# A change to a kernel

A Trainium2 kernel in raw Bass. Each change is traced through the code before it is run; then its result is given, and at the end why.

## The inputs

From the reference program:

~~~python
D_MODEL = 1024
BATCH = 1
SEQ = 512
DEPTH = 1
CHUNK = 64
QBLK = 128
A_QBLK = CHUNK
HEAD_DIM = 64
A_HEADS = 8
A_DIM = A_HEADS * HEAD_DIM
IDX_HEADS = 8
IDX_DIM = 64
TOPK_MAX = 256
B_HEADS = 8
B_DIM = B_HEADS * HEAD_DIM
C_HEADS = 4
C_HEAD_DIM = 128
C_DIM = C_HEADS * C_HEAD_DIM
N_MEM = 256
N_BRANCH = 3
D_FF = ((8 * D_MODEL // 3 + 255) // 256) * 256
REL_BUCKETS = 32
REL_MAX_DIST = 128
EPS = 1e-6
SPLIT_SIZES = (A_DIM, A_DIM, A_DIM, IDX_HEADS * IDX_DIM, IDX_DIM, IDX_HEADS,
               B_DIM, B_DIM, B_DIM, C_DIM, N_BRANCH * D_MODEL)
N_IN = sum(SPLIT_SIZES)
DEPTH_2 = 2
N_A = DEPTH_2 // 2
N_B = DEPTH_2 - N_A
PLE_DIM = 256
ROPE_THETA = 10000.0
A_HEADS_2 = 4
A_DQK = 128
A_DV = 256
A_QK = A_HEADS_2 * A_DQK
A_VW = A_HEADS_2 * A_DV
A_CONV = 4
A_CHUNK = 64
A_COLS = 2 * A_QK + 3 * A_VW + 2 * A_HEADS_2
B_KV_HEADS = 4
B_HD = 128
DILATED_GROUPS = ((128, 1), (512, 4), (2048, 16))
B_GROUPS = len(DILATED_GROUPS)
B_QW = B_GROUPS * B_KV_HEADS * B_HD
def setup_inputs(seed=0):
    out = dict(first_inputs(seed))
    for name, value in second_inputs(seed + 1).items():
        if name != "x":
            out[name + "_2"] = value
    return out
def setup_inputs(seed=0):
    import zlib
    import numpy as np
    out = dict(_drawn_inputs(seed))
    spreads = {}
    factors = {'b_gate': 8.0,
     'g_mem': 8.0,
     'g_mix_post': 3.319,
     'g_ffn_pre': 3.147,
     'g_ffn_post': 4.719,
     'hnorm_a_2': 3.598,
     'norm_kv_2': 8.0,
     'knorm_2': 8.0,
     'norm_b_2': 8.0,
     'qnorm_b_2': 8.0,
     'ple_norm_2': 7.307}
    for name, (base, spread) in spreads.items():
        noise = np.random.default_rng([zlib.crc32(name.encode()), seed]).standard_normal(out[name].shape)
        drawn = base * np.exp(spread * noise) if base else spread * noise
        out[name] = __import__('jax').numpy.asarray(drawn.astype(out[name].dtype))
    for name, factor in factors.items():
        out[name] = (out[name] * factor).astype(out[name].dtype)
    return out
~~~

## The kernel

This version passes the check below. Parts that the changes do not touch are left out, as marked.

~~~python
from contextlib import ExitStack
import math
import numpy as np
import concourse.bass as bass
from concourse import mybir
F32 = mybir.dt.float32
F32R = mybir.dt.float32r
ALU = mybir.AluOpType
ACT = mybir.ActivationFunctionType
AX_X = mybir.AxisListType.X
ds = bass.ds
P = 128
S = 512
NT = S // P
D = 1024
KD = D // P
# ... lines 17 to 22 left out
EPS = 1e-6
# ... lines 24 to 30 left out
STAGES = [("mk", 2), ("mv", 2), ("cq", 2), ("ik", 1), ("iq", 2), ("aqk", 4), ("av", 2), ("bqk", 4),
          ("bv", 2), ("gate", 24), ("wout", 4), ("ffn_in", NF), ("ffn_out", NF // 2),
          ("gt2", 1), ("qk2", 4), ("v2", 4), ("o2", 4), ("z2", 4), ("wout2", 4), ("pp0", 1), ("pg0", 4),
          ("kv3", 4), ("q3", 6), ("z3", 2), ("wout3", 2), ("pp1", 1), ("pg1", 4)]
WHOLE = ("wout", "ffn_out", "pp0", "pp1")
SHARES = {"wout": (0, 1), "ffn_out": (0, 1), "pp0": (1, 1), "pp1": (1, 1), "gt2": (0, 1), "o2": (8, 0), "z2": (8, 8), "kv3": (2, 6), "q3": (0, 12), "pg0": (8, 0),
          "pg1": (8, 0), "wout2": (0, 8), "wout3": (0, 8)}
BASE, EV_A, EV_V, COUNT = {}, {}, {}, dict(STAGES)
def _number_stages():
    g = a = v = 0
    for name, n in STAGES:
        BASE[name], EV_A[name], EV_V[name] = g, a, v
        da, dv = SHARES.get(name, (n, n))
# ... lines 44 to 56 stand in the diff
PIECES = {"post": 2, "fpost": 2, "g0": 2, "kv3": 2, "g1": 2}
WIDE = {"v2": 2, "o2": 2, "z2": 2, "wout2": 2, "pg0": 2, "kv3": 2, "q3": 3, "wout3": 2, "pg1": 2}
GROUPS = {**{n: 1 for n in WHOLE}, **WIDE}
GROUP_NO = {}
_n = 0
# ... lines 62 to 65 left out
V_GAIN = {n: 8 * i for i, n in enumerate(["x", "mem", "ffn", "a2", "kv3", "b3", "g0", "g1"])}
V_BGATE, V_CONV, V_HEAD, V_ROWS = 64, 88, 120, 128
SQ = {n: i for i, n in enumerate(["ident", "ntri", "nones", "bmask", "mmask", "adm"])}
# ... lines 69 to 115 left out
def over_slabs(eng, stage, body, first=0, count=None, unroll=2):
# ... lines 117 to 128 left out
def _program(nc, A, ctx):
# ... lines 130 to 133 left out
    def arena(name, kib, words, dtype=F32, parts=P):
        return place(name, ARENA + kib, words, dtype, parts)
# ... lines 136 to 170 left out
    head_ss = small("head_ss", 16)
    head_ms = small("head_ms", 16)
    head_rs = small("head_rs", 16)
    top8 = small("top8", 24)
    def const(name):
        return sq[:, SQ[name] * P:(SQ[name] + 1) * P]
    ROW = NT * D
# ... lines 178 to 217 left out
    o2, z2 = arena("o2", 33, ROW), arena("z2", 49, ROW)
    conv = [arena(f"conv{a}", 65 + 2 * a, S) for a in range(2)]
    convsig = [arena(f"convsig{a}", 69 + 2 * a, S) for a in range(2)]
    decay = [arena("decay0", 65, PACK), place("decay1", 80, PACK)]
# ... lines 222 to 228 stand in the diff
    k3, v3 = arena("k3", 16, NT * HALF), arena("v3", 24, NT * HALF)
    k3T, z3T = arena("k3T", 32, 4 * S), arena("z3T", 40, 4 * S)
    q3 = [arena(f"q3{g}", 48 + 8 * g, NT * HALF) for g in range(3)]
    q3T = arena("q3T", 0, 12 * S)
# ... lines 233 to 241 left out
    banks = ctx.enter_context(nc.psum_tensor("banks", [P, 8, 512], F32))
# ... lines 243 to 246 left out
    ld_onehot, bias_out, ld_bias, ld_gain, ld_p = (sem(n) for n in ("ld_onehot", "bias_out", "ld_bias", "ld_gain", "ld_p"))
# ... lines 248 to 252 left out
    t_done, t_hi, t_lo = sem("transposed"), sem("transposed_hi"), sem("transposed_lo")
# ... lines 254 to 270 left out
    m_abs, m_rows, m_colT, m_cols = (sem(n) for n in ("gate_rows_ln", "gate_rows", "gate_cols_T", "gate_cols"))
    m_s, m_e, m_em, m_w, m_out, m_h, m_ss, m_ms, m_rs, m_y = (sem(n) for n in (
# ... lines 273 to 296 left out
    def _(sp):
        for t in range(2):
            sp.dma_start(mem_rows[:, t * D:(t + 1) * D], A["mem"][t * P:(t + 1) * P, :]).then_inc(ld_mem[t], 16)
        sp.dma_start(sq[:], A["c_sq"]).then_inc(ld_const, 16)
        def load(stage, pieces, first=0, count=None, unroll=2):
            def body(i, s, j):
# ... lines 303 to 305 left out
                for dst, src in pieces(slot, s, j):
                    sp.dma_start(dst, src).then_inc(slab_in[slot], 16)
            over_slabs(sp, stage, body, first, count, unroll)
        def columns(w, c0, rows=D, width=256):
            kt = rows // P
            def pieces(slot, s, j):
                dst = slot_of(raw, slot, kt * width).rearrange("p (k c) -> p k c", k=kt)
# ... lines 313 to 315 left out
        def load_wide(stage, w):
            per = COUNT[stage] // WIDE[stage]
            for s in range(COUNT[stage]):
                g = BASE[stage] + s
                c, row = s // per, s % per * HALF
                dst = slot_of(raw, g % 2).rearrange("p (k c) -> p k c", k=4)
# ... lines 322 to 329 left out
        def index_pieces(slot, s, j):
            dst = slot_of(raw, slot).rearrange("p (k c) -> p k c", k=KD)
# ... lines 332 to 340 left out
        for rows, v in ((slice(V_CONV, V_CONV + 16), A["conv_a_2"][0:2]), (slice(V_CONV + 16, V_HEAD), A["conv_a_2"][2:4])):
            sp.dma_start(vec_rows[rows, :], v.rearrange("j (k p) -> (j k) p", p=P)).then_inc(ld_vec, 16)
        sp.dma_start(vec_rows[V_HEAD:V_ROWS, :], A["hnorm_a_2"].rearrange("(k p) -> k p", p=P)).then_inc(ld_vec, 16)
# ... lines 344 to 365 left out
        def ffn_pieces(slot, s, j):
            dst = slot_of(raw, slot).rearrange("p (b k c) -> p b k c", b=2, k=KD)
# ... lines 368 to 370 left out
        def gate_pieces(slot, s, j):
            dst = slot_of(raw, slot, KD * P).rearrange("p (k c) -> p k c", k=KD)
# ... lines 373 to 394 left out
    def _(pool):
        pool.memset(half_neg[:], -0.5).then_inc(raw_init, 1)
        def split_lo(g0, g1):
            def one(g, slot):
                pool.wait_ge(hi_made, g + 1)
                pool.tensor_tensor(slot_of(w_lo, slot), slot_of(raw, slot), slot_of(w_hi, slot).bitcast(F32),
                                   ALU.subtract).then_inc(lo_made, 1)
            n = g1 - g0
            if n >= 4:
                with pool.Fori(0, n // 2) as i:
                    for s in range(2):
                        one(g0 + s + 2 * i, (g0 + s) % 2)
                if n % 2:
                    one(g1 - 1, (g1 - 1) % 2)
            else:
                for g in range(g0, g1):
                    one(g, g % 2)
        def lo_quarter(g, quarter):
            c = slice((g % 2) * SLAB + quarter * SLAB // 4, (g % 2) * SLAB + (quarter + 1) * SLAB // 4)
            pool.wait_ge(hi_made, g + 1)
            ins = pool.tensor_tensor(w_lo[:, c], raw[:, c], w_hi[:, c].bitcast(F32), ALU.subtract)
            if quarter == 3:
                ins.then_inc(lo_made, 1)
# ... lines 418 to 436 left out
        pool.wait_ge(n_xs, SCALED["mem"] + 2)
# ... lines 438 to 443 left out
        for u in range(32):
# ... lines 445 to 448 left out
            pool.tensor_tensor(offset[u % 2][:, 0:n], bias[:, h * S:(h + 1) * S][:, 0:n][:, ::-1], masks[:, ROW_AT[t]:ROW_AT[t] + n],
                               ALU.add).then_inc(offset_made, 1)
# ... lines 451 to 454 left out
        for h in range(8):
            pool.wait_ge(st_a, h + 1)
            keep_causal(stick_a[h % 3], st_am, True)
            if 2 <= h < 6:
                lo_quarter(BASE["gate"] + 1, h - 2)
        split_lo(BASE["gate"] + 2, BASE["ffn_in"] + 1)
        roots_of_tiles("post", "ffn")
        split_lo(BASE["ffn_in"] + 1, BASE["gt2"] + 1)
        roots_of_tiles("fpost", "a2")
        split_lo(BASE["gt2"] + 1, BASE["wout2"] + 1)
        def head_root(h):
            pool.wait_ge(m_ms, h + 1)
            pool.tensor_tensor(head_rs[:, 4 * h:4 * h + 4], head_ms[:, 4 * h:4 * h + 4], half_neg[:, 0:4], ALU.pow).then_inc(m_rs, 1)
        for h in range(4):
            pool.wait_ge(m_e, h + 1)
# ... lines 470 to 478 stand in the diff
        def rope_root(n):
            pool.wait_ge(rp_ms, n + 1)
            pool.tensor_tensor(head_rs[:, 0:16], head_ms[:, 0:16], half_neg[:, 0:16], ALU.pow).then_inc(rp_rs, 1)
        split_lo(BASE["kv3"] + 1, BASE["kv3"] + 4)
        rope_root(0)
        split_lo(BASE["q3"], BASE["q3"] + 4)
        rope_root(1)
        split_lo(BASE["q3"] + 4, BASE["q3"] + 6)
        rope_root(2)
        split_lo(BASE["z3"], BASE["z3"] + 2)
        rope_root(3)
        split_lo(BASE["z3"] + 2, BASE["wout3"] + 2)
        for step in range(16):
# ... lines 492 to 496 left out
            pool.tensor_tensor(buf[:, S:S + n], buf[:, S:S + n], buf[:, 2 * S:2 * S + n], ALU.add).then_inc(w_sum, 1)
            pool.wait_ge(w_sum, 2 * step + 1)
            pool.tensor_tensor(buf[:, S + n - n0:S + n], buf[:, S + n - n0:S + n], buf[:, 0:n0], ALU.add).then_inc(w_sum, 1)
        split_lo(BASE["wout3"] + 2, BASE["pp1"] + 1)
        root("g1")
        split_lo(BASE["pp1"] + 1, SLABS)
    @block.tensor
    def _(pe):
# ... lines 505 to 508 left out
            mm(out, l_hi, r_lo, False, False)
            return mm(out, l_lo, r_hi, False, stop)
        def transposes(name, rows, tiles, tok_tiles=NT, first=0):
            scaled = SCALED.get(name)
            for k in range(first, first + tiles):
# ... lines 514 to 525 stand in the diff
            for ev, table, share in ((ev_a, EV_A, 0), (ev_v, EV_V, 1)):
                if stage in WHOLE or SHARES.get(stage, (1, 1))[share] == 0:
                    pe.wait_ge(ev, table[stage])
                elif BASE[stage] + s >= 2:
                    pe.wait_ge(ev, table[stage] + j - 1)
            pe.wait_ge(lo_made, g + 1)
            return slot
        def transposed_ahead(name, rows, tok_tiles=NT, begun=False):
            def ready(k):
                if k == 0 and not begun:
                    transposes(name, rows, 4, tok_tiles)
                pe.wait_ge(t_lo, TR[name] + k + 1)
                if k + 4 < KD:
                    transposes(name, rows, 1, tok_tiles, k + 4)
            return ready
        def rows_of(buf):
            return lambda t: buf[:, t * D:(t + 1) * D]
# ... lines 543 to 548 left out
        def gemm_T(stage, x_hi, x_lo, kt=KD, tok=S, first=0, count=None, after=None):
            def body(i, s, j, ready=None):
                slot = wait_slab(stage, i, s, j)
                hi = slot_of(w_hi, slot).rearrange("p (k c) -> p k c", k=kt)
                lo = slot_of(w_lo, slot).rearrange("p (k c) -> p k c", k=kt)
# ... lines 554 to 561 left out
        def gemm_wide(stage, c, x_hi, x_lo, half, kt=KD, ready=None, bank_free=None, between=None):
            per = kt // 4
            for s in range(per):
                g = BASE[stage] + per * c + s
                pe.wait_ge(lo_made, g + 1)
                hi, lo = (slot_of(w, g % 2).rearrange("p (k c) -> p k c", k=4) for w in (w_hi, w_lo))
                if s and between is not None:
                    between()
                for t in range(NT):
                    if s == 0 and bank_free is not None:
                        bank_free(t)
                    for k in range(4 * s, 4 * s + 4):
                        if t == 0 and ready is not None:
                            ready(k)
                        at_ = slice(k * S + t * P, k * S + (t + 1) * P)
                        ins = mm3(banks[:, 4 * half + t, :], x_hi[:, at_], x_lo[:, at_], hi[:, k % 4, :], lo[:, k % 4, :], k == 0, k == kt - 1)
                    if s == per - 1 and t < NT - 1:
                        ins.then_inc(tile_done, 1)
                ins.then_inc(slab_used, 1)
# ... lines 581 to 583 left out
        def gemm_rows(stage, x_hi, x_lo, kt=KD, tok=S, width=256, first=0, count=None, after=None, between=None):
            def body(i, s, j, ready=None):
                slot = wait_slab(stage, i, s, j)
                hi = slot_of(w_hi, slot, kt * width).rearrange("p (k c) -> p k c", k=kt)
                lo = slot_of(w_lo, slot, kt * width).rearrange("p (k c) -> p k c", k=kt)
# ... lines 589 to 603 left out
        pe.transpose(banks[:, 7, 0:P], vec_rows[:], const("ident")).then_inc(col_made, 1)
# ... lines 605 to 626 left out
        def products_beside(beside, rate, step):
            for n in range(rate * step, min(rate * (step + 1), 2 * KD * len(beside))):
# ... lines 629 to 632 left out
                hi, lo = (slot_of(w, slot).rearrange("p (k c) -> p k c", k=KD) for w in (w_hi, w_lo))
# ... lines 634 to 637 left out
        pe.wait_ge(t_lo, TR["ffn"])
# ... lines 639 to 641 left out
        for step in range(16 + LAG_OUT):
# ... lines 643 to 669 left out
        for t in range(1, NT):
            for h in range(8):
# ... lines 672 to 675 left out
                rows = slice(64 * (h % 2), 64 * (h % 2) + 64)
# ... lines 677 to 684 left out
        def pair_logits(n):
            pe.wait_ge(at_neg, U_A + n)
            for m in (n, n + 1):
                h, t = head_and_tile(m)
                rows = slice(64 * (m % 2), 64 * (m % 2) + 64)
# ... lines 690 to 704 left out
        for step in range(32 + LAG_OUT):
# ... lines 706 to 714 left out
        def gate_slab(i, s):
            slot = wait_slab("gate", i, s, s + 6 * i, 6)
            hi, lo = (slot_of(w, slot, 12 * P).rearrange("p (k c) -> p k c", k=12) for w in (w_hi, w_lo))
# ... lines 718 to 725 left out
        def stick_z_mm(h):
            rows = slice(64 * (h % 2), 64 * (h % 2) + 64)
# ... lines 728 to 747 left out
        for step in range(1, 8 + 2):
# ... lines 749 to 779 left out
        def gemm_whole(stage, x_hi, x_lo, ready=None):
            n = COUNT[stage]
            for s in range(n):
                slot = wait_slab(stage, 0, s, s)
                hi, lo = (slot_of(w, slot).rearrange("p (q d) -> p q d", q=2) for w in (w_hi, w_lo))
# ... lines 785 to 797 left out
        def body_ffn(i, s, j, ready=None):
            slot = wait_slab("ffn_in", i, s, j)
            for b in range(2):
                hi, lo = (slot_of(w, slot).rearrange("p (b k c) -> p b k c", b=2, k=KD) for w in (w_hi, w_lo))
# ... lines 802 to 809 left out
        def body_gt(i, s, j, ready=None):
            slot = wait_slab("gt2", i, s, j)
            hi, lo = (slot_of(w, slot, KD * P).rearrange("p (k c) -> p k c", k=KD) for w in (w_hi, w_lo))
# ... lines 813 to 819 left out
        gemm_wide("v2", 0, h_hi, h_lo, 1)
        wait_emptied(EV_A["v2"], EV_V["v2"])
        gemm_wide("v2", 1, h_hi, h_lo, 0)
        for c in range(2):
            wait_emptied(EV_A["v2"] + 2 * (c + 1), EV_V["v2"] + 2 * (c + 1))
            gemm_wide("o2", c, h_hi, h_lo, 1 - c)
        for c in range(2):
            pe.wait_ge(ev_a, EV_A["o2"] + 4 * (c + 1))
            gemm_wide("z2", c, h_hi, h_lo, 1 - c)
        pe.wait_ge(m_rows, 2)
        pe.wait_ge(ev_v, EV_V["z2"] + 4)
        for n, row in enumerate((a_row, em_row)):
            for t in range(NT):
                ins = pe.transpose(banks[:, 6, 16 * n + 4 * t:16 * n + 4 * t + 4], row[:, t * P:(t + 1) * P], const("ident")[0:4, 0:4])
# ... lines 834 to 840 stand in the diff
                h = step
                if h:
                    pe.wait_ge(m_e, h)
                mm(banks[:, 3, :], pick[0:4, h * P:(h + 1) * P], m_row[:], True, True).then_inc(m_s, 1)
                if h:
                    pe.wait_ge(m_w, h)
                for kt in range(NT):
                    ins = mm(flat[:, TILE_AT[kt]:TILE_AT[kt] + TILE_N[kt]], qk2T[:, (4 + h) * S + kt * P:(4 + h) * S + (kt + 1) * P],
                             qk2T[:, h * S + kt * P:(h + 1) * S], kt != 3, kt in (0, 2, 3), skip_group_check=True)
# ... lines 850 to 857 stand in the diff
                    for kt in range(t + 1):
# ... lines 859 to 868 stand in the diff
            pe.wait_ge(ev_a, EV_A[gate_stage])
            pe.wait_ge(ev_v, EV_V[gate_stage])
            gemm_wide(gate_stage, 0, h_hi, h_lo, 0, ready=transposed_ahead(g_name, rows_of(xs)))
            gemm_wide(gate_stage, 1, h_hi, h_lo, 1)
        gated_addition("g0", "pg0", "pp0", pT_hi, pT_lo)
        gemm_wide("kv3", 0, h_hi, h_lo, 0, ready=transposed_ahead("kv3", rows_of(xs)))
        gemm_wide("kv3", 1, h_hi, h_lo, 1)
        def rope_transposes(group):
# ... lines 877 to 879 left out
            for h in range(4):
                for t in range(NT):
                    ins = pe.transpose(banks[:, 4 * half + h, t * P:(t + 1) * P], src[:, t * HALF + h * P:t * HALF + (h + 1) * P], const("ident"))
# ... lines 883 to 885 left out
        def rows_of_p1():
            pe.wait_ge(ev_v, EV_V["q3"] + 8)
            pe.wait_ge(ld_p, 32)
# ... lines 889 to 896 left out
        pe.wait_ge(t_lo, TR["g1"])
        rope_transposes(2)
        free = rope_copied(2)
        for s in range(COUNT["z3"]):
            g = BASE["z3"] + s
            pe.wait_ge(lo_made, g + 1)
            hi, lo = (slot_of(w, g % 2).rearrange("p (k c) -> p k c", k=KD) for w in (w_hi, w_lo))
# ... lines 904 to 921 left out
        for step in range(16 + LAG_OUT):
# ... lines 923 to 942 left out
        hi, lo = (slot_of(w, g % 2).rearrange("p (k c) -> p k c", k=4) for w in (w_hi, w_lo))
# ... lines 944 to 954 left out
    def _(act):
# ... lines 956 to 962 left out
        def split_hi(i, stage, s, unroll=2):
            if BASE[stage] + s + 1 >= SLABS:
                return
            g, slot, turn = at(BASE[stage], i, s + 1, unroll)
            act.wait_ge(slab_in[slot], 32 * (turn + 1))
            if BASE[stage] + s + 1 >= 2:
                act.wait_ge(slab_used, g - 1)
            act.activation(slot_of(w_hi, slot), slot_of(raw, slot), ACT.Copy).then_inc(hi_made, 1)
        def each_slab(stage, empty, first=0, count=None, unroll=2, split_first=True):
# ... lines 972 to 983 left out
        def to_T(dst, tok=S, scale=1.0, shift=0):
            def empty(i, s, j, slot):
                act.activation(dst[:, ds((2 * j + shift) * tok, tok)], banks[:, 2 * slot, 0:tok], ACT.Copy, scale=scale).then_inc(ev_a, 1)
            return empty
        def to_rows(dst, width, tiles=NT):
            rows = dst[:].rearrange("p (t d) -> p t d", d=width)
            def empty(i, s, j, slot):
                act.activation(rows[:, 0:tiles // 2, ds(256 * j, 256)],
                               banks[:, 2 * slot, 0:128 * tiles].rearrange("p (t c) -> p t c", c=256), ACT.Copy).then_inc(ev_a, 1)
            return empty
        def sigmoid_T(dst):
            def empty(i, s, j, slot):
                act.activation(dst[:, ds(2 * j * S, 2 * S)], flat[:, 1024 * slot:1024 * slot + 1024], ACT.Sigmoid).then_inc(ev_a, 1)
            return empty
        def sigmoid_rows(dst):
            rows = dst[:].rearrange("p (t d) -> p t d", d=D)
# ... lines 1000 to 1013 left out
        def split_group(stage, c, split_first=True):
            per = COUNT[stage] // WIDE[stage]
            for s in range(per * c, per * (c + 1)):
                if s or split_first:
                    split_hi(0, stage, s)
        def sigmoid_group(stage, c, half, dst):
            for t in range(NT):
                wait_tile(act, stage, t, c)
                act.activation(dst[:, t * D + 512 * c:t * D + 512 * c + 512], banks[:, 4 * half + t, :], ACT.Sigmoid).then_inc(ev_a, 1)
        def load_p(layer):
            act.dma_start((p_rows, p_rows2)[layer][:].rearrange("p (t d) -> p t d", t=NT), A["p_2"][layer].rearrange("(t p) d -> p t d", p=P)).then_inc(ld_p, 16)
        def transposed_hi(name, tiles, gain, dst, tok=S, first=0):
            for k in range(first, tiles):
# ... lines 1027 to 1033 stand in the diff
                           accum_out=total[:, word_of(u):word_of(u) + 1]).then_inc(at_exp, 1)
        def copy_probs(u, dst, n, tr=None):
            act.wait_ge(at_tr, u + 1)
            if u >= 2:
                act.wait_ge(at_out, u - 1)
            act.activation(dst[:, 0:n], banks[:, 6, 0:n], ACT.Copy).then_inc(at_trc, 1)
        U_C, U_A, U_D = 0, 16, 48
        for t in range(2):
            act.wait_ge(ld_mem[t], 16)
            squares("mem", t, mem_rows[:, t * D:(t + 1) * D])
        act.wait_ge(slab_in[0], 32)
        act.activation(slot_of(w_hi, 0), slot_of(raw, 0), ACT.Copy).then_inc(hi_made, 1)
        split_hi(0, "mk", 0)
# ... lines 1047 to 1071 left out
        empty_c = {("ik", 0): lambda i, s, j, slot: act.activation(ikT[:], banks[:, 2 * slot, :], ACT.Copy).then_inc(ev_a, 1),
                   ("iq", 0): to_T(iqT), ("iq", 1): to_T(iqT)}
        for step in range(16 + LAG_OUT):
# ... lines 1075 to 1079 left out
            if (step - LAG_OUT) % 4 == 3 and step >= LAG_OUT:
                h = (step - LAG_OUT) // 4
                act.wait_ge(at_out, U_C + 4 * h + 4)
                act.activation(yc_hi[:, h * S:(h + 1) * S], banks[:, 7, :], ACT.Copy).then_inc(at_hi, 1)
# ... lines 1084 to 1086 left out
        for t in range(1, NT):
            for h in range(8):
# ... lines 1089 to 1091 left out
                act.activation(relu[:, (n % 2) * S:(n % 2) * S + (t + 1) * P], banks[:, 4 + n % 4, 0:(t + 1) * P], ACT.Relu,
                               scale=0.125).then_inc(x_relu, 1)
# ... lines 1094 to 1101 left out
        for step in range(32 + LAG_OUT):
# ... lines 1103 to 1107 left out
            if (step - LAG_OUT) % 8 == 7 and step >= LAG_OUT:
                pair = (step - LAG_OUT) // 8
                act.wait_ge(at_out, U_A + 8 * pair + 8)
                act.activation(ya_hi[:, pair * S:(pair + 1) * S], banks[:, 7, :], ACT.Copy).then_inc(at_hi, 1)
# ... lines 1112 to 1115 left out
        for step in range(8 + 2):
# ... lines 1117 to 1134 left out
            if step >= 2 and step % 2 == 1:
                pair = (step - 2) // 2
                act.wait_ge(st_pv, 2 * pair + 2)
                act.activation(yb_hi[:, pair * S:(pair + 1) * S], banks[:, pair % 2, :], ACT.Copy).then_inc(st_hi, 1)
# ... lines 1139 to 1201 left out
        for c in range(2):
            split_group("v2", c)
            for t in (0, 2):
                wait_tile(act, "v2", t, c)
                act.activation(rows_v[:, t, 2 * c:2 * c + 2, 0:256], banks[:, 4 * (1 - c) + t, :].rearrange("p (h c) -> p h c", h=2),
                               ACT.Copy).then_inc(ev_a, 1)
# ... lines 1208 to 1213 left out
        act.wait_ge(slab_used, BASE["wout2"])
        load_p(0)
        act.wait_ge(m_cols, 1)
        act.activation(em_col[:], em_col[:], ACT.Exp).then_inc(m_cols, 1)
        for step in range(4 + 2):
            if step < 4:
                h = step
                act.wait_ge(m_s, 2 * h + 1)
                if h >= 2:
                    act.wait_ge(m_w, h - 1)
                for kt in range(NT):
# ... lines 1225 to 1230 stand in the diff
                    act.wait_ge(m_ss, h)
                for t in range(NT):
                    act.wait_ge(m_h, 4 * h + t + 1)
# ... lines 1234 to 1243 stand in the diff
                for t in range(NT):
                    act.wait_ge(ev_v, EV_V[out_stage] + 4 * c + t + 1)
                    square_columns(g_name, c, t)
            split_hi(0, plain_stage, 0)
            for t in range(NT):
                wait_tile(act, plain_stage, t)
                ins = act.activation(ple_proj[:, t * D:t * D + 512], banks[:, 2 * t, :], ACT.Copy)
            ins.then_inc(ev_a, 1)
            split_hi(0, gate_stage, 0)
# ... lines 1253 to 1278 left out
        def rope_copies(group):
            half = (group + 1) % 2
            for h in range(4):
                n = 4 * group + h
                dst = k3T[:, h * S:(h + 1) * S] if group == 0 else q3T[:, (n - 4) * S:(n - 3) * S]
                act.wait_ge(rp_T, n + 1)
                act.activation(dst, banks[:, 4 * half + h, :], ACT.Copy).then_inc(rp_Tc, 1)
# ... lines 1286 to 1293 left out
        for t in (0, 2):
            wait_tile(act, "kv3", t, 1)
            act.activation(v3[:, t * HALF:(t + 1) * HALF], banks[:, 4 + t, :], ACT.Copy).then_inc(ev_a, 1)
# ... lines 1297 to 1320 left out
        for step in range(16 + LAG_OUT):
# ... lines 1322 to 1324 left out
            if step < 16:
# ... lines 1326 to 1333 left out
                act.activation(rest, rest, ACT.Exp, bias=negmax[:, b + 2:b + 3], scale=-1.0, accum_out=total[:, b + 1:b + 2]).then_inc(at_exp, 1)
        gated_addition("wout3", "g1", "pg1", "pp1", 8, None)
    @block.vector
    def _(dve):
# ... lines 1338 to 1342 left out
        def each_slab(stage, empty, first=0, count=None):
# ... lines 1344 to 1348 left out
        def to_T(dst, tok=S, scale=1.0):
            def empty(i, s, j, slot):
                dve.tensor_scalar(dst[:, ds((2 * j + 1) * tok, tok)], banks[:, 2 * slot + 1, 0:tok], scale, None, ALU.mult).then_inc(ev_v, 1)
            return empty
        def to_rows(dst, width, tiles=NT):
            rows = dst[:].rearrange("p (t d) -> p t d", d=width)
# ... lines 1355 to 1366 left out
        def mean_squares(norm, tiles=NT, first=0):
# ... lines 1368 to 1370 left out
            if norm not in ("post", "ffn", "fpost", "a2"):
                dve.wait_ge(n_sq, SQUARES[norm] + (8 if norm in ("g0", "kv3", "g1") else tiles))
            link(dve.tensor_reduce(meansq[:, c], pieces, AX_X, ALU.add))
            dve.tensor_scalar(meansq[:, c], meansq[:, c], 1.0 / D, EPS, ALU.mult, ALU.add).then_inc(n_ms, 1)
# ... lines 1375 to 1378 left out
        def scaled_rows(norm, root_no, src, dst, tiles=NT):
            dve.wait_ge(n_rs, root_no)
            for t in range(tiles):
                dve.tensor_scalar(dst[:, t * D:(t + 1) * D], src[:, t * D:(t + 1) * D], root_of(norm, t), None, ALU.mult).then_inc(n_xs, 1)
        def transposed_lo(name, tiles, gain, hi, lo, tok=S, first=0):
            for k in range(first, tiles):
# ... lines 1385 to 1391 stand in the diff
            b = word_of(u)
            link(dve.reciprocal(inverse[:, b:b + 1], total[:, b:b + 1]))
            dve.tensor_scalar(buf[:, 0:n], buf[:, 0:n], inverse[:, b:b + 1], None, ALU.mult).then_inc(at_norm, 1)
        def output_lo(count, bank, hi, lo, k):
            dve.wait_ge(at_hi, count)
            dve.tensor_tensor(lo[:, k * S:(k + 1) * S], bank, hi[:, k * S:(k + 1) * S].bitcast(F32), ALU.subtract).then_inc(at_lo, 1)
# ... lines 1398 to 1400 left out
        mem_root = mean_squares("mem", 2)
        scaled_rows("mem", mem_root, mem_rows, xs_mem, 2)
# ... lines 1403 to 1418 left out
        def index_weights(i, s, j, slot):
            dve.tensor_scalar(iw_row[:], banks[0:8, 2 * slot + 1, :], 8.0 ** -0.5, None, ALU.mult).then_inc(ev_v, 1)
        empty_c = {("ik", 0): index_weights, ("iq", 0): to_T(iqT), ("iq", 1): to_T(iqT)}
        for step in range(16 + LAG_OUT):
# ... lines 1423 to 1436 left out
        to_T(aqkT, scale=0.125)(0, 0, 0, BASE["aqk"] % 2)
# ... lines 1438 to 1441 left out
        for t in range(1, NT):
            score = masks[:, ROW_AT[t]:ROW_AT[t] + (t + 1) * P]
            for h in range(8):
# ... lines 1445 to 1447 left out
                if h == 0:
                    if n == 0:
                        dve.wait_ge(iw_made, 1)
                    dve.tensor_scalar(score, r, w, None, ALU.mult).then_inc(x_acc, 1)
                else:
                    dve.wait_ge(x_acc, n)
                    dve.scalar_tensor_tensor(out=score, in0=r, scalar=w, in1=score, op0=ALU.mult, op1=ALU.add).then_inc(x_acc, 1)
# ... lines 1455 to 1488 left out
        for step in range(32 + LAG_OUT):
# ... lines 1490 to 1506 left out
        for step in range(8 + 2):
# ... lines 1508 to 1530 left out
        with dve.Fori(0, KD // 2) as i:
            for s in range(6):
# ... lines 1533 to 1535 left out
                dst = summed if branch == 0 else term
                dve.tensor_tensor(dst[:], gate[slot][:], banks[:, 2 * slot + 1, :], ALU.mult).then_inc(ev_v, 1)
                dve.wait_ge(ev_v, EV_V["gate"] + j + 1)
                if branch:
                    dve.tensor_tensor(summed[:], summed[:], term[:], ALU.add).then_inc(merge_step, 1)
                    dve.wait_ge(merge_step, 3 * ft + branch)
                if branch == 2:
                    hi, lo = merged_hi[:, ds(ft * S, S)], merged_lo[:, ds(ft * S, S)]
                    dve.tensor_copy(hi, summed[:]).then_inc(merge_step, 1)
                    dve.wait_ge(merge_step, 3 * ft + 3)
                    dve.tensor_tensor(lo, summed[:], hi.bitcast(F32), ALU.subtract).then_inc(lo_merged, 1)
                    dve.wait_ge(lo_merged, ft + 1)
        def projection(stage, post, pre, gains_loaded, tiles_before):
# ... lines 1549 to 1553 left out
            for t in range(NT):
# ... lines 1555 to 1565 left out
                dve.scalar_tensor_tensor(out=R3[:, t], in0=rows_out[:, t * D:(t + 1) * D], scalar=root_of(post, t), in1=R3[:, t],
                                         op0=ALU.mult, op1=ALU.add).then_inc(r_tile, 1)
# ... lines 1568 to 1570 left out
            for t in range(NT):
# ... lines 1572 to 1574 left out
                dve.tensor_scalar(xs[:, t * D:(t + 1) * D], R3[:, t], root_of(pre, t), None, ALU.mult).then_inc(n_xs, 1)
        projection("wout", "post", "ffn", 16, 0)
        transposed_lo("ffn", KD, V_GAIN["ffn"], h_hi, h_lo)
        def ffn_product(i, s, j, slot):
            dve.wait_ge(ev_a, EV_A["ffn_in"] + j + 1)
            dve.tensor_tensor(ff_prod[:], ff_sig[:], banks[:, 2 * slot, :], ALU.mult).then_inc(ffn_step, 1)
            dve.wait_ge(ffn_step, 2 * j + 1)
            dve.tensor_tensor(ff_prod[:], ff_prod[:], banks[:, 2 * slot + 1, :], ALU.mult).then_inc(ev_v, 1)
            dve.wait_ge(ev_v, EV_V["ffn_in"] + j + 1)
            hi, lo = f_hi[:, ds(j * S, S)], f_lo[:, ds(j * S, S)]
            dve.tensor_copy(hi, ff_prod[:]).then_inc(ffn_step, 1)
            dve.wait_ge(ffn_step, 2 * j + 2)
            dve.tensor_tensor(lo, ff_prod[:], hi.bitcast(F32), ALU.subtract).then_inc(lo_ffn, 1)
# ... lines 1588 to 1596 left out
        dve.tensor_scalar(i_row[:], gt_bank[0:4, :], gate_bias[0:4, 0:1], None, ALU.add).then_inc(ev_v, 1)
        dve.wait_ge(ev_v, EV_V["qk2"])
        dve.tensor_scalar(f_row[:], f_row[:], gate_bias[0:4, 1:2], None, ALU.add).then_inc(m_rows, 1)
        for s in range(COUNT["qk2"]):
# ... lines 1601 to 1612 left out
            for b in range(2):
# ... lines 1614 to 1618 left out
                dve.scalar_tensor_tensor(out=qk2T[:, f * S:(f + 1) * S], in0=conv[b][:], scalar=1.0 if f < 4 else 128.0 ** -0.5,
                                         in1=convsig[b][:], op0=ALU.mult, op1=ALU.mult).then_inc(ev_v if b else cv_mul, 1)
# ... lines 1621 to 1634 left out
        for c in range(2):
            for t in range(NT):
                dve.wait_ge(ev_a, EV_A["z2"] + 4 * c + t + 1)
                part = z2[:, t * D + 512 * c:t * D + 512 * c + 512]
                dve.tensor_tensor(part, banks[:, 4 * (1 - c) + t, :], part, ALU.mult).then_inc(ev_v, 1)
        dve.wait_ge(m_colT, 1)
        dve.tensor_copy(em_col[:], banks[:, 6, 16:32])
        dve.tensor_copy(a_col[:], banks[:, 6, 0:16]).then_inc(m_cols, 1)
        for step in range(4 + 2):
            if step < 4:
                h = step
                dve.wait_ge(m_em, h + 1)
                dve.wait_ge(m_s, 2 * h + 2)
# ... lines 1648 to 1653 stand in the diff
                    i4 = slice(4 * t + h, 4 * t + h + 1)
                    y = o2[:, t * D + h * 256:t * D + (h + 1) * 256]
                    dve.wait_ge(m_out, 4 * h + t + 1)
                    link(dve.tensor_scalar(den[:, i4], banks[:, 4 + t, 256:257], -1.0, em_col[:, i4], ALU.mult, ALU.max))
                    link(dve.tensor_tensor(den[:, i4], banks[:, 4 + t, 256:257], den[:, i4], ALU.max))
# ... lines 1659 to 1677 stand in the diff
                    part = R3[:, t, 512 * c:512 * c + 512]
                    wait_tile(dve, out_stage, t, c)
                    dve.tensor_tensor(part, banks[:, 4 * c + t, :], part, ALU.add).then_inc(ev_v, 1)
            dve.wait_ge(ev_v, EV_V[plain_stage])
# ... lines 1682 to 1689 left out
            for j in range(2 * NT):
# ... lines 1691 to 1693 left out
                dve.tensor_tensor(R3[:, t, c], R3[:, t, c], gates[:, t, c], ALU.add).then_inc(r_cols, 1)
# ... lines 1695 to 1709 left out
        def rope_rows(group):
            dst = k3 if group == 0 else q3[group - 1]
            half = 0 if group == 0 else (group + 1) % 2
            for t in range(NT):
# ... lines 1714 to 1722 left out
                dve.tensor_tensor(dst[:, t * HALF:(t + 1) * HALF], bank, turned[:], ALU.add).then_inc(ev_v, 1)
# ... lines 1724 to 1726 left out
            dve.tensor_scalar(head_ms[:, 0:16], head_ss[:, 0:16], 1.0 / P, EPS, ALU.mult, ALU.add).then_inc(rp_ms, 1)
# ... lines 1728 to 1741 left out
        for s in range(COUNT["z3"]):
            dve.wait_ge(ev_a, EV_A["z3"] + s + 1)
            part = z3T[:, 2 * s * S:2 * (s + 1) * S]
            dve.tensor_tensor(part, flat[:, 2048 + 1024 * s:3072 + 1024 * s], part, ALU.mult).then_inc(ev_v, 1)
        dve.wait_ge(rp_Tc, 16)
        for step in range(16 + LAG_OUT):
# ... lines 1748 to 1762 left out
            if 2 <= step <= 17:
# ... lines 1764 to 1770 left out
                dve.tensor_scalar(buf[:, S:S + n], buf[:, S:S + n], inverse[:, b:b + 1], None, ALU.mult).then_inc(at_norm, 1)
            if (step - LAG_OUT) % 4 == 3 and step >= LAG_OUT:
                h = (step - LAG_OUT) // 4
                y, hi, lo = prob_y[:], y3_hi[:, h * S:(h + 1) * S], y3_lo[:, h * S:(h + 1) * S]
                dve.wait_ge(at_out, U_D + 4 * h + 4)
                dve.tensor_tensor(y, banks[:, 7, :], z3T[:, h * S:(h + 1) * S], ALU.mult).then_inc(at_y, 1)
                dve.wait_ge(at_y, h + 1)
                link(dve.tensor_copy(hi, y))
                dve.tensor_tensor(lo, y, hi.bitcast(F32), ALU.subtract).then_inc(at_lo, 1)
# ... lines 1780 to 1811 left out
~~~

## The check

Each version is built for the chip and then run in the instruction-level simulator with its race detector on. The run must end, and the outputs must be finite and agree with the reference within bounds. A version can fail by a data race, a semaphore race, a deadlock, NaN or inf, wrong values, a read of memory that it has not written, or a refusal by the build. The simulator fills memory that was never written with NaN and refuses most reads of bytes that still belong to an earlier tile.

## Change 1, to the kernel above

~~~diff
--- before.py
+++ after.py
@@ -44,13 +44,16 @@
         g, a, v = g + n, a + da, v + dv
     return g
 SLABS = _number_stages()
-TRANSPOSES = [("vec", 0), ("mem", KD), ("x", KD), ("ffn", KD), ("a2", KD), ("p0", 2), ("y2", KD), ("g0", KD),
+TRANSPOSES = [("vec", 0), ("mem", KD), ("x", KD), ("ffn", KD), ("a2", KD), ("y2", 4), ("p0", 2), ("y2b", 4), ("g0", KD),
               ("kv3", KD), ("b3", KD), ("p1", 2), ("g1", KD)]
 TR = {}
 _n = 0
 for _name, _k in TRANSPOSES:
     TR[_name] = _n
     _n += _k
+TR["y2b"] -= 4
+def transposed_bank(name, k):
+    return {"y2": k, "p0": 4 + k, "y2b": 4 + (k - 2) % 4}.get(name, 4 + (TR[name] + k) % 4)
 NORMS = {n: i for i, n in enumerate(["mem", "x", "post", "ffn", "fpost", "a2", "g0", "kv3", "g1"])}
 SQUARES = {"mem": 0, "x": 2, "post": 6, "ffn": 6, "fpost": 14, "a2": 14, "g0": 22, "kv3": 30, "g1": 38}
 SCALED = {"mem": 0, "x": 2, "ffn": 6, "a2": 10, "g0": 14, "kv3": 18, "g1": 22}
@@ -222,7 +225,7 @@
     wts = [arena("wts0", 70, PACK), place("wts1", 85, PACK)]
     rows4 = [arena(n, 75 + 2 * i, S, parts=4) for i, n in enumerate(["i_row", "f_row", "nf_row", "a_row", "m_row", "em_row"])]
     i_row, f_row, nf_row, a_row, m_row, em_row = rows4
-    y2_hi, y2_lo = arena("y2_hi", 0, KD * S, F32R), arena("y2_lo", 16, KD * S, F32R)
+    y2_hi, y2_lo = arena("y2_hi", 0, KD * S, F32R), arena("y2_lo", 65, KD * S, F32R)
     ple_proj, ple_gate = arena("ple_proj", 33, ROW), arena("ple_gate", 49, ROW)
     p_rows = place("p_rows", 64, NT * 256)
     pT_hi, pT_lo = place("pT_hi", 68, 2 * S, F32R), place("pT_lo", 72, 2 * S, F32R)
@@ -470,9 +473,10 @@
             keep_causal(decay[h % 2], m_em, False)
             if h >= 2:
                 head_root(h - 2)
+            lo_quarter(BASE["wout2"] + 1, h)
         head_root(2)
         head_root(3)
-        split_lo(BASE["wout2"] + 1, BASE["pp0"] + 1)
+        split_lo(BASE["wout2"] + 2, BASE["pp0"] + 1)
         root("g0")
         split_lo(BASE["pp0"] + 1, BASE["kv3"] + 1)
         root("kv3")
@@ -514,12 +518,12 @@
                 n = TR[name] + k
                 if n >= 4:
                     pe.wait_ge(t_lo, n - 3)
-                if name == "y2":
+                if name in ("y2", "y2b"):
                     pe.wait_ge(m_y, k // 2 + 1)
                 for t in range(tok_tiles):
                     if k == 0 and scaled is not None:
                         pe.wait_ge(n_xs, scaled + t + 1)
-                    ins = pe.transpose(banks[:, 4 + n % 4, t * P:(t + 1) * P], rows(t)[:, k * P:(k + 1) * P], const("ident"))
+                    ins = pe.transpose(banks[:, transposed_bank(name, k), t * P:(t + 1) * P], rows(t)[:, k * P:(k + 1) * P], const("ident"))
                 ins.then_inc(t_done, 1)
         def wait_slab(stage, i, s, j, unroll=2):
             g, slot, _ = at(BASE[stage], i, s, unroll)
@@ -834,7 +838,6 @@
         ins.then_inc(m_colT, 1)
         pe.wait_ge(ev_a, EV_A["wout2"])
         pe.wait_ge(ev_v, EV_V["wout2"])
-        pe.wait_ge(m_cols, 2)
         pe.wait_ge(ld_late, 48)
         for step in range(4 + 1):
             if step < 4:
@@ -850,8 +853,11 @@
                 ins.then_inc(m_s, 1)
             if step >= 1:
                 h = step - 1
+                if step == 1:
+                    pe.wait_ge(m_cols, 2)
                 if step == 4:
                     pe.wait_ge(m_w, 4)
+                    transposes("y2", rows_of(o2), 2)
                 for t in range(NT):
                     if h:
                         pe.wait_ge(m_h, 4 * (h - 1) + t + 1)
@@ -859,10 +865,13 @@
                         off = TILE_AT[kt] + (t - kt) * P
                         ins = mm(banks[:, 4 + t, 0:V1W], wts[h % 2][:, off:off + P], v1[:, (4 * kt + h) * V1W:(4 * kt + h + 1) * V1W], kt == 0, kt == t)
                     ins.then_inc(m_out, 1)
-        pe.wait_ge(m_h, 16)
-        pe.wait_ge(ld_p, 16)
-        transposes("p0", lambda t: p_rows[:, t * 256:(t + 1) * 256], 2)
-        gemm_wide("wout2", 0, y2_hi, y2_lo, 0, ready=transposed_ahead("y2", rows_of(o2)))
+        transposes("y2", rows_of(o2), 2, first=2)
+        def rest_of_y2():
+            pe.wait_ge(m_h, 16)
+            pe.wait_ge(ld_p, 16)
+            transposes("p0", lambda t: p_rows[:, t * 256:(t + 1) * 256], 2)
+            transposes("y2b", rows_of(o2), 4, first=4)
+        gemm_wide("wout2", 0, y2_hi, y2_lo, 0, ready=lambda k: pe.wait_ge(t_lo, TR["y2" if k < 4 else "y2b"] + k + 1), between=rest_of_y2)
         gemm_wide("wout2", 1, y2_hi, y2_lo, 1)
         def gated_addition(g_name, gate_stage, plain_stage, p_hi, p_lo):
             gemm_whole(plain_stage, p_hi, p_lo)
@@ -1027,7 +1036,7 @@
                 n = TR[name] + k
                 act.wait_ge(t_done, n + 1)
                 scale = 1.0 if gain is None else col[:, gain + k:gain + k + 1]
-                act.activation(dst[:, k * tok:(k + 1) * tok], banks[:, 4 + n % 4, 0:tok], ACT.Copy, scale=scale).then_inc(t_hi, 1)
+                act.activation(dst[:, k * tok:(k + 1) * tok], banks[:, transposed_bank(name, k), 0:tok], ACT.Copy, scale=scale).then_inc(t_hi, 1)
         def exponents(u, buf, n):
             act.wait_ge(at_neg, u + 1)
             act.activation(buf[:, 0:n], buf[:, 0:n], ACT.Exp, bias=negmax[:, word_of(u):word_of(u) + 1], scale=-1.0,
@@ -1225,6 +1234,8 @@
                     ins = act.activation(decay[h % 2][:, TILE_AT[kt]:TILE_AT[kt] + TILE_N[kt]], banks[:, 3, kt * P:], ACT.Exp,
                                          bias=a_col[:, 4 * kt + h:4 * kt + h + 1], scale=-1.0)
                 ins.then_inc(m_e, 1)
+                if step == 0:
+                    split_hi(0, "wout2", 0)
             if step >= 2:
                 h = step - 2
                 if h:
@@ -1234,10 +1245,11 @@
                     ins = act.activation(junk[:, 256 * t:256 * t + 256], o2[:, t * D + h * 256:t * D + (h + 1) * 256], ACT.Square,
                                          accum_out=head_ss[:, 4 * h + t:4 * h + t + 1])
                 ins.then_inc(m_ss, 1)
+            if step >= 4:
+                transposed_hi("y2", 2 * step - 6, V_HEAD, y2_hi, first=2 * step - 8)
         act.wait_ge(m_ss, 4)
         transposed_hi("p0", 2, None, pT_hi)
-        split_hi(0, "wout2", 0)
-        transposed_hi("y2", KD, V_HEAD, y2_hi)
+        transposed_hi("y2b", KD, V_HEAD, y2_hi, first=4)
         def gated_addition(out_stage, g_name, gate_stage, plain_stage, cols_before, next_norm):
             for c in range(2):
                 split_group(out_stage, c, False)
@@ -1385,7 +1397,7 @@
                 n = TR[name] + k
                 dve.wait_ge(t_hi, n + 1)
                 scale = 1.0 if gain is None else col[:, gain + k:gain + k + 1]
-                dve.scalar_tensor_tensor(out=lo[:, k * tok:(k + 1) * tok], in0=banks[:, 4 + n % 4, 0:tok], scalar=scale,
+                dve.scalar_tensor_tensor(out=lo[:, k * tok:(k + 1) * tok], in0=banks[:, transposed_bank(name, k), 0:tok], scalar=scale,
                                          in1=hi[:, k * tok:(k + 1) * tok].bitcast(F32), op0=ALU.mult, op1=ALU.subtract).then_inc(t_lo, 1)
         def normalise(u, buf, n):
             dve.wait_ge(at_exp, u + 1)
@@ -1648,6 +1660,13 @@
                 if h >= 2:
                     dve.wait_ge(m_out, 4 * (h - 1))
                 dve.tensor_tensor(wts[h % 2][:], flat[:, 0:PACK], decay[h % 2][:], ALU.mult).then_inc(m_w, 1)
+            if step >= 2:
+                h = step - 2
+                dve.wait_ge(m_ss, h + 1)
+                c = slice(4 * h, 4 * h + 4)
+                dve.tensor_scalar(head_ms[:, c], head_ss[:, c], 1.0 / 256, EPS, ALU.mult, ALU.add).then_inc(m_ms, 1)
+            if step == 4:
+                transposed_lo("y2", 2, V_HEAD, y2_hi, y2_lo)
             if 1 <= step <= 4:
                 h = step - 1
                 for t in range(NT):
@@ -1659,19 +1678,18 @@
                     link(dve.reciprocal(den_inv[:, i4], den[:, i4]))
                     dve.scalar_tensor_tensor(out=y, in0=banks[:, 4 + t, 0:256], scalar=den_inv[:, i4], in1=y, op0=ALU.mult,
                                              op1=ALU.mult).then_inc(m_h, 1)
-                if h == 3:
-                    transposed_lo("p0", 2, None, pT_hi, pT_lo)
-            for h in ([step - 2] if 2 <= step <= 4 else [3] if step == 5 else []):
-                dve.wait_ge(m_ss, h + 1)
-                c = slice(4 * h, 4 * h + 4)
-                dve.tensor_scalar(head_ms[:, c], head_ss[:, c], 1.0 / 256, EPS, ALU.mult, ALU.add).then_inc(m_ms, 1)
+            if step == 4:
+                transposed_lo("y2", 4, V_HEAD, y2_hi, y2_lo, first=2)
+            if step >= 2:
+                h = step - 2
                 dve.wait_ge(m_rs, h + 1)
                 for t in range(NT):
                     c = slice(t * D + h * 256, t * D + (h + 1) * 256)
                     ins = dve.scalar_tensor_tensor(out=o2[:, c], in0=o2[:, c], scalar=head_rs[:, 4 * h + t:4 * h + t + 1], in1=z2[:, c],
                                                    op0=ALU.mult, op1=ALU.mult)
                 ins.then_inc(m_y, 1)
-        transposed_lo("y2", KD, V_HEAD, y2_hi, y2_lo)
+        transposed_lo("p0", 2, None, pT_hi, pT_lo)
+        transposed_lo("y2b", KD, V_HEAD, y2_hi, y2_lo, first=4)
         def gated_addition(out_stage, g_name, gate_stage, plain_stage):
             for c in range(2):
                 for t in range(NT):
~~~

### Trace

1. The hunks, in order.
 - `TRANSPOSES`: y2 is split into `y2` (4) and `y2b` (4) around `p0`. `TR["y2b"] -= 4`, and `transposed_bank` is new.
 - `y2_lo` moves from arena KiB 16 to 65.
 - Pool: `lo_quarter(BASE["wout2"] + 1, h)` in the head loop; the later `split_lo` starts one slab later.
 - PE `transposes`: the m_y guard takes y2b, and the bank comes from the helper.
 - PE head loop: the `m_cols` wait moves to step 1; y2 transposes 0,1 come before the PV products of head 3, and 2,3 after them.
 - PE wout2: `rest_of_y2` runs between the two slabs of group 0.
 - ACT and DVE transposed copies use the helper.
 - ACT: `split_hi(0,"wout2",0)` at step 0; y2 hi copies at steps 4 and 5; y2b after the loop.
 - DVE: the m_ms computation moves ahead of the tiles; y2 lo copies at step 4; p0 and y2b after the loop.

2. Numbering. mem 0, x 8, ffn 16, a2 24, y2 32, p0 36, y2b 38-4=34, g0 42. So y2 k=0..3 gives n=32..35, p0 gives 36,37, and y2b k=4..7 gives 34+k=38..41. The counter has no gap, and g0 keeps its old 42. Banks: y2 uses 0,1,2,3; p0 uses 4,5; y2b uses 4+(k-2)%4 = 6,7,4,5; g0 starts at 4+42%4=6. Calls: `transposes(...,4,first=4)` runs k=4..7; `transposed_hi("y2b", KD, ..., first=4)` also runs 4..7; ACT `2*step-8` to `2*step-6` gives 0..1 at step 4 and 2..3 at step 5. DVE matches with (2) and (4, first=2).

3. Is a bank reused before its reader ends? y2b k=6 (n=40, bank 4) waits t_lo>=37, so p0 k=0 has been read; k=7 (bank 5) waits 38. k=4,5 use banks 6,7, last read by the DVE tiles of head 3, and `pe.wait_ge(m_h, 16)` precedes. The same wait covers p0 in 4,5. g0 k=0 in bank 6 waits t_lo>=39, that is n=38. Reuse in banks 4-7 is ordered.

4. y2 in banks 0-3. The scores `flat[:, 0:PACK]` take banks 0-2, and bank 3 holds the broadcast row. k=0,1 follow `pe.wait_ge(m_w, 4)`, so the DVE read of head 3's scores is complete. Could ACT still read bank 3 when k=3 is written? ACT's decay for head 3 gives m_e=4, Pool waits that before m_em=4, DVE waits `m_em, h + 1` before m_w=4, and PE waits m_w=4. The chain is complete.

5. wout2 group 0 overwrites banks 0-3. For t=0 it calls `ready(k)`: t_lo>=32+k+1 for k=0..3. Bank 0 is written first after t_lo>=33, when y2 k=0 has had both readers. Banks 1-3 are reached at t=1..3, after ready(3), t_lo>=36. The between-slab transposes fall inside open accumulation groups; does their first-matmul clearing destroy partial sums? The Trainium skill's PSUM page limits that clearing to the bank written. The groups are in 0-3 and the transposes in 4-7. Group 1 writes banks 4-7 only after ready(7), t_lo>=42, so every p0 and y2b bank has been emptied.

6. Deadlock: the tail by hand.
 - DVE step 2: wts[2], waits m_ss 1 (ACT step 2, from m_h 4 of DVE step 1), m_ms 1, tiles of head 1, m_rs 1, m_y 1. Pool's h=2 makes m_em 3 before `head_root(0)`, so wts[2] is not held by it.
 - DVE step 3: m_w 4, m_ms 2, m_h 12, m_y 2.
 - PE step 4: m_w 4, m_y>=1, transposes n=32,33, then PV head 3 with m_h up to 12.
 - ACT step 4: m_h 9..12, m_ss 3, then t_done 33,34.
 - DVE step 4: m_ss 3, m_ms 3, t_hi 33,34, tiles of head 3 (m_out 13..16, PE after the transposes), m_h 16, then t_hi 35,36.
 - ACT step 5: m_h 13..16, m_ss 4, then t_done 35,36. PE issues those needing m_y 2 only, given at DVE step 3.
 - DVE then: m_rs 3, m_y 3; step 5: m_ms 4, m_rs 4, m_y 4.
 
 Nothing in this chain needs a later member. After it, `rest_of_y2` needs m_y 3 (k=4,5) and 4 (k=6,7); n=40 needs t_lo 37, which comes from ACT p0 hi and DVE p0 lo, both ahead of y2b on their queues.

7. Slab 1 of wout2. ACT step 0 makes its hi half. `slab_used >= g-1 = BASE["wout2"]` was already waited by ACT before `load_p(0)`, so the slot is free. Pool quarters h=0..3 each wait hi_made, and quarter 3 increments lo_made. Head 3's Pool turn needs `head_root(1)`, m_ms 2, from DVE step 3; no cycle. `split_lo(BASE+2, BASE+5)` handles 3 slabs by the plain branch, so each slab counts once. ACT's later `split_group(..., False)` skips s=0, so no slab is split twice. The load lines of SP are left out; the previous slab in that raw slot was finished by Pool before the loop.

8. The moved m_cols wait. DVE copies bank 6 into em_col and a_col; PE writes bank 6 first in PV of head 0, t=2, at step 1, after `m_cols, 2`. Step 0 touches banks 0-3 only, covered by the retained ev_a/ev_v waits. ACT's decay has its own m_cols 1 wait. DVE reads em_col after m_out, which follows PE's wait. The order survives.

9. y2_lo at 65..81, 2 KiB per k. Old occupants: decay0 65-70, wts0 70-75, i_row 75-77, f_row 77-79, nf_row 79-81; a_row begins at 81 and m_row at 83, untouched. k=0,1 (65-69) lie in decay0, last used by head 2 on DVE at step 2, after Pool. k=2,3 (69-73) reach wts0, read by PE for head 2; DVE writes them after m_out 16. Had k=2 been written before head 3's tiles this would be looser, but m_out 12 precedes there too. k=4 uses the rest of wts0; k=5..7 cover rows consumed before the loop: PE waits m_rows 2 and transposes only a_row and em_row. `ple_gate` ends at 65. q3[2] (64-72) is written by rope work much later.

10. y2_hi stays at 0 but is now written at ACT step 4. The declarations of qk2T and v1 are left out. If qk2T is there, its last reads are the head-3 scores, ordered by m_w 4 before t_done 33. If v1 were there, head 3's products would still read it; the move of only y2_lo away from 16 fits v1 at 16, but no printed line decides it.

11. o2 itself. PE reads head 0 columns after m_y 1, head 1 after 2, and so on; two k per head of 256 columns matches `k // 2 + 1`. DVE overwrites o2 head h after m_ss h+1, so ACT's squares are done. head_ms is still written after m_ss and read by Pool after m_ms; the early placement drops no wait. p0 still waits ld_p 16.

12. Weighing. No printed line yields a fault. The riskiest new access is the y2 transpose and copy traffic beside head 3's products. `pe.wait_ge(m_w, 4)` closes the PSUM side and m_out 16 the wts0 side. The remaining doubt is the unseen placement at arena 0..16 and any unseen DMA into 65..81. The forecast is a pass.

Verdict before the run: it passes the check (chance of passing: 82 in 100).

### Result

The version passed the check. It also gave the right result on a Trainium2 chip.

## Why change 1 passed

A near version failed with a data race:

~~~text
RaceCondition: Single-core race (core 0)
WRITE(y2_lo_153) without proper synchronization with prior op READ(v1_135) which is PE instruction #5344, but this WRITE is only synchronized with PE instructions through #5337.
Prior Instruction I-5716 :  PE Matmult wait:S[mlstm_h]>=12 out=[dt.float32@banks_set+3584:[[4096, 128], [1, 257]]] in=[dt.float32@v1_135_set+771:[[4112, 128], [1, 257]], dt.float32@wts1_145_set+384:[[1280, 128], [1, 128]]] start_tensor_calc=True stop_tensor_calc=False tile_size=(128, 128) tile_position=(0, 0) 
[cut]
~~~

From that version to this one:

~~~diff
--- before.py
+++ after.py
@@ -226,5 +226,5 @@
     rows4 = [arena(n, 75 + 2 * i, S, parts=4) for i, n in enumerate(["i_row", "f_row", "nf_row", "a_row", "m_row", "em_row"])]
     i_row, f_row, nf_row, a_row, m_row, em_row = rows4
-    y2_hi, y2_lo = arena("y2_hi", 0, KD * S, F32R), arena("y2_lo", 16, KD * S, F32R)
+    y2_hi, y2_lo = arena("y2_hi", 0, KD * S, F32R), arena("y2_lo", 65, KD * S, F32R)
     ple_proj, ple_gate = arena("ple_proj", 33, ROW), arena("ple_gate", 49, ROW)
     p_rows = place("p_rows", 64, NT * 256)
~~~

The easiest place to break is the early y2 low copy. At step 4 DVE runs `transposed_lo("y2", 2, ...)` before waiting `m_out` 13 to 16 for head 3. Its `t_hi` waits order it only after the transposes, which PE issues before head 3's products.

The line that keeps it right is `arena("y2_lo", 65, ...)`. Words 0 to 1023 then cover 65 to 69, inside `decay0` (65 to 70), last read by DVE for head 2 at step 2. Copies 2 and 3 reach `wts0` only after `m_out` 16.

The near version kept 16. Its message names the pair: a write of `y2_lo` against PE reading `v1` at offset 771 = 3 * 257, head 3, kt 0, into bank 7, with `mlstm_h` 12, so t = 3. That is the seventh product of head 3, and 5344 - 5337 = 7, so the write was ordered only through the last early transpose. The write is likely k=1: with `v1` at 16 its words 512 to 1023 meet 771 to 1027, while k=0 misses them. The kernel before the change also had 16, but wrote all of `y2_lo` after the loop, past `m_out` 16. The deciding rule, that a write needs an order after prior reads of its bytes, comes from the message.

The trace in hindsight. Step 9 decided it: it places copies 0 and 1 in `decay0`, after its last reader, and copies 2 and 3 behind `m_out` 16. Step 10 inferred `v1` at 16 from the move alone, its placement being left out; the near version's message confirms that `y2_lo` at 16 overlaps `v1`. Steps 7 and 10 also rested on left-out lines (the SP loads, and what lies at arena 0 to 16); the passing run shows no checker fault there. Step 12 named the `m_w` and `m_out` closures but left out the `decay0` closure of step 9, which covers copies 0 and 1; the near version puts those copies at 16 instead and so tests where they are placed.

To carry over. When a copy is moved ahead of the last products of a loop, list every tensor sharing its destination bytes and check that the copy's own waits come after that tensor's last reader; a wait on earlier transposes does not cover products issued after them.
